# Three rotating slots for the expert blocks in the up projection, with multiplies moved, and a rebalanced final layer norm split between the vector and scalar engines

A Trainium2 kernel in raw Bass, reviewed for correctness before it was run.

## The reference

~~~python
import math
import jax, jax.numpy as jnp
from jax import lax
import numpy as np
D_MODEL = 2048
BATCH = 1
SEQ = 256
DEPTH = 1
A_HEADS = 16
A_HEAD_DIM = 128
A_PATTERNS = ((128, 1), (512, 4), (2048, 16))
A_BLOCK = 128
A_WIDTH = A_HEADS * A_HEAD_DIM
B_HEADS = 16
Q_LORA = 512
KV_LORA = 512
QK_NOPE = 128
QK_ROPE = 64
V_HEAD = 128
ROPE_THETA = 10000.0
Q_BLOCK = 128
N_KEYS = 128
N_EXPERTS = N_KEYS * N_KEYS
PEER_HEADS = 8
PEER_QDIM = 256
PEER_TOPK = 16
PEER_CHUNK = 128
LN_EPS = 1e-5
RMS_EPS = 1e-6
ALPHA = (2.0 * DEPTH) ** 0.25
BETA = (8.0 * DEPTH) ** -0.25
NEG = -1e30
IN_SIZES = (A_WIDTH, A_WIDTH, A_WIDTH, Q_LORA, KV_LORA, QK_ROPE, 2 * D_MODEL)
IN_WIDTH = sum(IN_SIZES)
IN_SPLITS = tuple(int(v) for v in np.cumsum(IN_SIZES)[:-1])
kernel_name = 'hybrid_dilated_mla_peer_deepnorm'
def layer_norm(x, g, b):
    xf = x.astype(jnp.float32)
    mu = jnp.mean(xf, axis=-1, keepdims=True)
    var = jnp.mean(jnp.square(xf - mu), axis=-1, keepdims=True)
    return ((xf - mu) * lax.rsqrt(var + LN_EPS) * g + b).astype(x.dtype)
def rms_norm(x, g):
    xf = x.astype(jnp.float32)
    ms = jnp.mean(jnp.square(xf), axis=-1, keepdims=True)
    return (xf * lax.rsqrt(ms + RMS_EPS) * g).astype(x.dtype)
def apply_rope(t, positions):
    half = t.shape[-1] // 2
    inv_freq = ROPE_THETA ** (-jnp.arange(half, dtype=jnp.float32) / half)
    ang = positions.astype(jnp.float32)[:, None] * inv_freq[None, :]
    cos = jnp.cos(ang)[:, None, :].astype(t.dtype)
    sin = jnp.sin(ang)[:, None, :].astype(t.dtype)
    t1, t2 = t[..., :half], t[..., half:]
    return jnp.concatenate([t1 * cos - t2 * sin, t1 * sin + t2 * cos], axis=-1)
def alibi_slopes(n_heads):
    return jnp.power(2.0, -8.0 * jnp.arange(1, n_heads + 1, dtype=jnp.float32) / n_heads)
def dilated_window_attention(q, k, v, window, dilation, slopes):
    B, S, H, Dh = q.shape
    steps = window // dilation
    L = S // dilation
    nb = -(-L // A_BLOCK)
    Lp = nb * A_BLOCK
    def to_sub(t):
        t = t.reshape(B, L, dilation, H, Dh).transpose(0, 2, 3, 1, 4)
        t = jnp.pad(t, ((0, 0), (0, 0), (0, 0), (0, Lp - L), (0, 0)))
        return t.reshape(B, dilation, H, nb, A_BLOCK, Dh)
    def with_prev(t):
        prev = jnp.pad(t, ((0, 0), (0, 0), (0, 0), (1, 0), (0, 0), (0, 0)))[:, :, :, :-1]
        return jnp.concatenate([prev, t], axis=4)
    qb = to_sub(q)
    kw = with_prev(to_sub(k))
    vw = with_prev(to_sub(v))
    s = jnp.einsum('bdhnqc,bdhnkc->bdhnqk', qb, kw).astype(jnp.float32) * (Dh ** -0.5)
    i = jnp.arange(A_BLOCK)[:, None]
    c = jnp.arange(2 * A_BLOCK)[None, :]
    rel = A_BLOCK + i - c
    band = (rel >= 0) & (rel <= steps)
    blk = jnp.arange(nb)[:, None, None]
    valid = band[None] & (blk * A_BLOCK + c[None] >= A_BLOCK)
    bias = -slopes[:, None, None] * (dilation * rel).astype(jnp.float32)
    logits = jnp.where(valid, s + bias[None, None, :, None], NEG)
    m = jnp.max(logits, axis=-1, keepdims=True)
    p = jnp.exp(logits - m)
    z = jnp.sum(p, axis=-1, keepdims=True)
    o = jnp.einsum('bdhnqk,bdhnkc->bdhnqc', p / z, vw).astype(q.dtype)
    lse = (m + jnp.log(z))[..., 0]
    o = o.reshape(B, dilation, H, Lp, Dh)[:, :, :, :L].transpose(0, 3, 1, 2, 4).reshape(B, S, H, Dh)
    lse = lse.reshape(B, dilation, H, Lp)[:, :, :, :L].transpose(0, 3, 1, 2).reshape(B, S, H)
    return o, lse
def mla_attention(q_nope, q_rope, k_nope, k_rope, v):
    B, S, H, _ = q_nope.shape
    nq = S // Q_BLOCK
    scale = (QK_NOPE + QK_ROPE) ** -0.5
    kpos = jnp.arange(S)
    def block(args):
        qn, qr, start = args
        s = (jnp.einsum('bqhc,bkhc->bhqk', qn, k_nope)
             + jnp.einsum('bqhr,bkr->bhqk', qr, k_rope)).astype(jnp.float32) * scale
        qpos = start + jnp.arange(Q_BLOCK)
        s = jnp.where(kpos[None, :] <= qpos[:, None], s, NEG)
        p = jax.nn.softmax(s, axis=-1)
        return jnp.einsum('bhqk,bkhc->bqhc', p, v).astype(v.dtype)
    qn_b = q_nope.reshape(B, nq, Q_BLOCK, H, QK_NOPE).transpose(1, 0, 2, 3, 4)
    qr_b = q_rope.reshape(B, nq, Q_BLOCK, H, QK_ROPE).transpose(1, 0, 2, 3, 4)
    starts = jnp.arange(nq, dtype=jnp.int32) * Q_BLOCK
    out = lax.map(block, (qn_b, qr_b, starts))
    return out.transpose(1, 0, 2, 3, 4).reshape(B, S, H, V_HEAD)
def peer(x, w_query, sub_keys_1, sub_keys_2, expert_down, expert_up):
    B, S, D = x.shape
    q = (x @ w_query).reshape(B, S, PEER_HEADS, 2, PEER_QDIM // 2)
    s1 = jnp.einsum('bshc,kc->bshk', q[..., 0, :], sub_keys_1).astype(jnp.float32)
    s2 = jnp.einsum('bshc,kc->bshk', q[..., 1, :], sub_keys_2).astype(jnp.float32)
    v1, i1 = lax.top_k(s1, PEER_TOPK)
    v2, i2 = lax.top_k(s2, PEER_TOPK)
    cand_s = (v1[..., :, None] + v2[..., None, :]).reshape(B, S, PEER_HEADS, PEER_TOPK * PEER_TOPK)
    cand_i = (i1[..., :, None] * N_KEYS + i2[..., None, :]).reshape(B, S, PEER_HEADS, PEER_TOPK * PEER_TOPK)
    top_s, pos = lax.top_k(cand_s, PEER_TOPK)
    expert_idx = jnp.take_along_axis(cand_i, pos, axis=-1)
    gates = jax.nn.softmax(top_s, axis=-1)
    T = B * S
    nc = T // PEER_CHUNK
    E = PEER_HEADS * PEER_TOPK
    xc = x.reshape(nc, PEER_CHUNK, D)
    ec = expert_idx.reshape(nc, PEER_CHUNK, E)
    gc = gates.reshape(nc, PEER_CHUNK, E).astype(x.dtype)
    def chunk(args):
        xt, et, gt = args
        u = expert_down[et]
        h = jax.nn.gelu(jnp.einsum('cd,ced->ce', xt, u), approximate=False)
        vv = expert_up[et]
        return jnp.einsum('ce,ced->cd', gt * h, vv)
    y = lax.map(chunk, (xc, ec, gc))
    return y.reshape(B, S, D)
def setup_inputs(seed: int = 0) -> dict:
    key = jax.random.key(seed)
    ks = jax.random.split(key, 24)
    f32 = jnp.float32
    def normal(k, shape, scale):
        return jax.random.normal(k, shape, f32) * scale
    x = normal(ks[0], (BATCH, SEQ, D_MODEL), 1.0)
    in_scale = jnp.concatenate([jnp.ones((2 * A_WIDTH,), f32), jnp.full((A_WIDTH,), BETA, f32),
                                jnp.ones((IN_WIDTH - 3 * A_WIDTH,), f32)])
    w_in = normal(ks[1], (DEPTH, D_MODEL, IN_WIDTH), D_MODEL ** -0.5) * in_scale
    b_gates = normal(ks[2], (DEPTH, 2 * D_MODEL), 0.02)
    a_w_out = normal(ks[3], (DEPTH, A_WIDTH, D_MODEL), A_WIDTH ** -0.5)
    mla_q_norm = 1.0 + normal(ks[4], (DEPTH, Q_LORA), 0.02)
    mla_w_uq = normal(ks[5], (DEPTH, Q_LORA, B_HEADS * (QK_NOPE + QK_ROPE)), Q_LORA ** -0.5)
    mla_kv_norm = 1.0 + normal(ks[6], (DEPTH, KV_LORA), 0.02)
    ukv_scale = jnp.concatenate([jnp.ones((QK_NOPE,), f32), jnp.full((V_HEAD,), BETA, f32)])
    mla_w_ukv = (normal(ks[7], (DEPTH, KV_LORA, B_HEADS, QK_NOPE + V_HEAD), KV_LORA ** -0.5)
                 * ukv_scale).reshape(DEPTH, KV_LORA, B_HEADS * (QK_NOPE + V_HEAD))
    mla_w_out = normal(ks[8], (DEPTH, B_HEADS * V_HEAD, D_MODEL), (B_HEADS * V_HEAD) ** -0.5)
    w_out = normal(ks[9], (DEPTH, D_MODEL, D_MODEL), BETA * D_MODEL ** -0.5)
    ln1_g = 1.0 + normal(ks[10], (DEPTH, D_MODEL), 0.02)
    ln1_b = normal(ks[11], (DEPTH, D_MODEL), 0.02)
    peer_w_query = normal(ks[12], (DEPTH, D_MODEL, PEER_HEADS * PEER_QDIM), D_MODEL ** -0.5)
    peer_sub_keys_1 = normal(ks[13], (DEPTH, N_KEYS, PEER_QDIM // 2), (PEER_QDIM // 2) ** -0.5)
    peer_sub_keys_2 = normal(ks[14], (DEPTH, N_KEYS, PEER_QDIM // 2), (PEER_QDIM // 2) ** -0.5)
    peer_expert_down = normal(ks[15], (DEPTH, N_EXPERTS, D_MODEL), D_MODEL ** -0.5)
    peer_expert_up = normal(ks[16], (DEPTH, N_EXPERTS, D_MODEL), BETA)
    ln2_g = 1.0 + normal(ks[17], (DEPTH, D_MODEL), 0.02)
    ln2_b = normal(ks[18], (DEPTH, D_MODEL), 0.02)
    return {'x': x, 'w_in': w_in, 'b_gates': b_gates, 'a_w_out': a_w_out,
            'mla_q_norm': mla_q_norm, 'mla_w_uq': mla_w_uq, 'mla_kv_norm': mla_kv_norm,
            'mla_w_ukv': mla_w_ukv, 'mla_w_out': mla_w_out, 'w_out': w_out,
            'ln1_g': ln1_g, 'ln1_b': ln1_b, 'peer_w_query': peer_w_query,
            'peer_sub_keys_1': peer_sub_keys_1, 'peer_sub_keys_2': peer_sub_keys_2,
            'peer_expert_down': peer_expert_down, 'peer_expert_up': peer_expert_up,
            'ln2_g': ln2_g, 'ln2_b': ln2_b}
def reference(x, w_in, b_gates, a_w_out, mla_q_norm, mla_w_uq, mla_kv_norm, mla_w_ukv,
              mla_w_out, w_out, ln1_g, ln1_b, peer_w_query, peer_sub_keys_1, peer_sub_keys_2,
              peer_expert_down, peer_expert_up, ln2_g, ln2_b):
    B, S, D = x.shape
    positions = jnp.arange(S, dtype=jnp.int32)
    slopes = alibi_slopes(A_HEADS)
    h = x
    for l in range(DEPTH):
        proj = h @ w_in[l]
        qa, ka, va, cq, ckv, kr, gate_pre = jnp.split(proj, IN_SPLITS, axis=-1)
        gates = jax.nn.sigmoid(gate_pre + b_gates[l])
        g_a, g_b = gates[..., :D_MODEL], gates[..., D_MODEL:]
        qa = qa.reshape(B, S, A_HEADS, A_HEAD_DIM)
        ka = ka.reshape(B, S, A_HEADS, A_HEAD_DIM)
        va = va.reshape(B, S, A_HEADS, A_HEAD_DIM)
        outs, lses = [], []
        for window, dilation in A_PATTERNS:
            o_g, lse_g = dilated_window_attention(qa, ka, va, window, dilation, slopes)
            outs.append(o_g)
            lses.append(lse_g)
        w_pat = jax.nn.softmax(jnp.stack(lses, axis=0), axis=0).astype(h.dtype)
        y_a = jnp.einsum('gbsh,gbshc->bshc', w_pat, jnp.stack(outs, axis=0)).reshape(B, S, A_WIDTH)
        y_a = y_a @ a_w_out[l]
        cq = rms_norm(cq, mla_q_norm[l])
        q_b = (cq @ mla_w_uq[l]).reshape(B, S, B_HEADS, QK_NOPE + QK_ROPE)
        q_nope = q_b[..., :QK_NOPE]
        q_rope = apply_rope(q_b[..., QK_NOPE:], positions)
        ckv = rms_norm(ckv, mla_kv_norm[l])
        kv = (ckv @ mla_w_ukv[l]).reshape(B, S, B_HEADS, QK_NOPE + V_HEAD)
        k_nope, v_b = kv[..., :QK_NOPE], kv[..., QK_NOPE:]
        k_rope = apply_rope(kr[:, :, None, :], positions)[:, :, 0]
        y_b = mla_attention(q_nope, q_rope, k_nope, k_rope, v_b).reshape(B, S, B_HEADS * V_HEAD)
        y_b = y_b @ mla_w_out[l]
        mix = (g_a * y_a + g_b * y_b) @ w_out[l]
        h = layer_norm(ALPHA * h + mix, ln1_g[l], ln1_b[l])
        y_p = peer(h, peer_w_query[l], peer_sub_keys_1[l], peer_sub_keys_2[l],
                   peer_expert_down[l], peer_expert_up[l])
        h = layer_norm(ALPHA * h + y_p, ln2_g[l], ln2_b[l])
    return h
_drawn_inputs = setup_inputs
def setup_inputs(seed=0):
    import zlib
    import numpy as np
    out = dict(_drawn_inputs(seed))
    spreads = {}
    factors = {'b_gates': 8.0, 'mla_q_norm': 8.0, 'mla_kv_norm': 8.0, 'ln2_g': 2.827, 'ln2_b': 2.842}
    for name, (base, spread) in spreads.items():
        noise = np.random.default_rng([zlib.crc32(name.encode()), seed]).standard_normal(out[name].shape)
        drawn = base * np.exp(spread * noise) if base else spread * noise
        out[name] = __import__('jax').numpy.asarray(drawn.astype(out[name].dtype))
    for name, factor in factors.items():
        out[name] = (out[name] * factor).astype(out[name].dtype)
    return out
~~~

## The kernel before

This version passed the check below.

Parts that the change does not touch are left out, as marked.

~~~python
import math
from contextlib import ExitStack
import numpy as np
import concourse.bass as bass
from concourse import mybir
F32 = mybir.dt.float32
F32R = mybir.dt.float32r
U32 = mybir.dt.uint32
ALU = mybir.AluOpType
ACT = mybir.ActivationFunctionType
AX_X = mybir.AxisListType.X
P = 128
T = 256
TT = T // P
D = 2048
KD = D // P
HEADS = 16
LORA = 512
KL = LORA // P
ROPE = 64
NOPE = 128
NKEYS = 128
PEER_HEADS = 8
TOPK = 16
SLOTS = PEER_HEADS * TOPK
LN_EPS = 1e-5
RMS_EPS = 1e-6
ALPHA = 2.0 ** 0.25
NEG = -1e30
SCALE_A = 128 ** -0.5
SCALE_B = (NOPE + ROPE) ** -0.5
PATTERNS = ((128, 1), (512, 4), (2048, 16))
T_QKVG = 0
T_LAT = T_QKVG + 4 * HEADS
T_GB = T_LAT + 2 * KL + 1
T_MLA = T_GB + KD
T_MO = T_MLA + 2 * HEADS
T_WO = T_MO + KD
T_WQ = T_WO + KD
T_DN = T_WQ + KD
T_UP = T_DN + NKEYS
N_TILES = T_UP + NKEYS
HALF = 1024
WARM = 10
WIDE = 384
UNITS = PEER_HEADS * TT
BLANKS = NKEYS // 4
ROUTED = 16
DENSE = T - ROUTED
ROUTED_AT = P - ROUTED
GROUPS = P // ROUTED
COLUMNS = SLOTS // GROUPS
ROW_BUFS = 4
FIRST_UNITS = [(1, h) for h in range(5)]
LATER_UNITS = [(1, 5), (0, 0), (1, 6), (0, 1), (1, 7)] + [(0, h) for h in range(2, 8)]
FETCH_AT = [0, 12, 24, 36, 48, 64, 77, 86, 96, 104, 109, 112, 117, 121, 124, 128]
DOT_TILES = [52, 58, 64, 70, 76, 82] + list(range(85, 105, 2))
GELU_TILES = [89, 97, 105]
GELU_COLS = [slice(0, 8), slice(8, 12), slice(12, 16)]
UNIT_AT = [0] + [5 * u - 4 if u < 8 else 36 + 6 * (u - 8) for u in range(1, UNITS)] + [84]
C_D, C_NA, C_NB, C_C = 0, 384, 768, 1152
C_ROPE = 1536
C_ID = C_ROPE + T
C_ONE = C_ID + P
C_IOTA = C_ONE + P
C_SLOPE = C_IOTA + TOPK
C_TOKEN = C_SLOPE + HEADS
N_CONST = C_TOKEN + 16
C_SIN = N_CONST
S_BG, S_QN, S_KN, S_G1, S_B1 = 0, 2 * KD, 2 * KD + KL, 2 * KD + 2 * KL, 3 * KD + 2 * KL
S_G2, S_B2, S_SEL = 4 * KD + 2 * KL, 5 * KD + 2 * KL, 6 * KD + 2 * KL
N_SMALL = S_SEL + ROUTED
BLOCKS = NKEYS // 4
PASS = NKEYS // 2
KEPT, SLOTS_M = 6, 21
RESIDENT = SLOTS_M - 2
USES = list(range(BLOCKS)) + [BLOCKS - 2, BLOCKS - 1] + list(range(BLOCKS - 2))
USE_SLOT = [b if b < RESIDENT else RESIDENT + b % 2 for b in range(BLOCKS)] + [RESIDENT, RESIDENT + 1] + list(range(RESIDENT)) + [
    RESIDENT, RESIDENT + 1] + list(range(BLOCKS - RESIDENT - 4))
MULT_USES = list(range(BLOCKS)) + list(range(BLOCKS + SLOTS_M, 2 * BLOCKS))
MULT_AT = [2 * u - 2 for u in range(BLOCKS)] + [2 * (BLOCKS + 8 + 2 * j) for j in range(BLOCKS - SLOTS_M)]
X_AT = [2 * (BLOCKS + 3) + 3 * c for c in range(COLUMNS)]
class Tile:
    def __init__(self, const, i=0, step=0):
        self.const, self.i, self.step = const, i, step
        self.par = const % 2
        self.n = i * step + const if step else const
        self.pair = i * (step // 2) + const // 2 if step else const // 2
    def next(self):
        return Tile(self.const + 1, self.i, self.step)
    def half(self, hf):
        return self.n * 2 + hf
    def slot(self, hf):
        return 2 * self.par + hf
class Chain:
    def __init__(self, eng, sem):
        self.eng, self.sem, self.base, self.k = eng, sem, 0, 0
    def link(self, ins):
        ins.then_inc(self.sem, 1)
        self.k += 1
        self.eng.wait_ge(self.sem, self.base + self.k)
    def enter(self, i, per, first=0):
        self.outer = self.base + self.k
        self.per = per
        self.base, self.k = i * per + (self.outer - first * per), 0
# ... lines 106 to 108 left out
def build(nc, stream, x_t, const_in, small_in, keys_t, rows_dram, up_rows, y_out, a_dram, g_dram):
    ctx = ExitStack()
    def sb(name, shape, dt=F32, stack=ctx):
        return stack.enter_context(nc.sbuf_tensor(name, shape, dt))
    def sem(name):
        return ctx.enter_context(nc.semaphore(name))
# ... lines 115 to 119 left out
    w_lo = [(w_first, w_second)[s % 2][:, 1, s // 2, :] for s in range(4)]
    small = sb("small", [P, N_SMALL])
    stat = sb("stat", [P, 16])
    carrier = sb("carrier", [P, 16])
# ... lines 124 to 129 left out
    a_hi, a_lo = a_all[:, :, 0:T], a_all[:, :, T:2 * T]
    res = sb("res", [P, KD, T])
    cst = sb("cst", [P, N_CONST])
    sb("gap_b", [P, 80])
# ... lines 134 to 151 left out
    peer_mem = ExitStack()
    keep = sb("keep", [P, KEPT, 4, DENSE], F32, peer_mem)
    routed = sb("routed", [P, 3, COLUMNS], U32, peer_mem)
    u_b = sb("u_b", [P, COLUMNS], F32, peer_mem)
# ... lines 156 to 192 left out
    ps = ctx.enter_context(nc.psum_tensor("ps", [P, 8 * 512], F32))
# ... lines 194 to 210 left out
    cn_ready, c_hi_r, c_lo_r, kr_ready, rope_q = sem("cn_ready"), sem("c_hi_r"), sem("c_lo_r"), sem("kr_ready"), sem("rope_q")
    mix_f, mix_hi, mix_lo = sem("mix_f"), sem("mix_hi"), sem("mix_lo")
    r_hi_r, r_lo_r, cols_hi, cols_lo = sem("r_hi_r"), sem("r_lo_r"), sem("cols_hi"), sem("cols_lo")
    csum_ready, gain_ready, q_ready, q_scaled, q_done = (
        sem("csum_ready"), sem("gain_ready"), sem("q_ready"), sem("q_scaled"), sem("q_done"))
    r_ready, mean_ready, cen_ready, csq_ready, cvar_ready = sem("r_ready"), sem("mean_ready"), sem("cen_ready"), sem("csq_ready"), sem("cvar_ready")
    h1_ready, h1_hi, h1_lo = sem("h1_ready"), sem("h1_hi"), sem("h1_lo")
    sc_mm, sc_ready, ht_mm, ht_ready = sem("sc_mm"), sem("sc_ready"), sem("ht_mm"), sem("ht_ready")
    a_out = [sem("a_out0"), sem("a_out1")]
    top_ready, gexp_ready, slots_ready = sem("top_ready"), sem("gexp_ready"), sem("slots_ready")
    warm_ready = sem("warm_ready")
    blank_ready, g_zero, g_put = sem("blank_ready"), sem("g_zero"), [sem("g_put0"), sem("g_put1")]
    pad_ready = sem("pad_ready")
    rows_in, routed_in, row_in = sem("rows_in"), sem("routed_in"), [sem(f"row_in{b}") for b in range(ROW_BUFS)]
    part_ready, gelu_done = sem("part_ready"), sem("gelu_done")
    dot_ready, ub_gelu, vb_ready = sem("dot_ready"), sem("ub_gelu"), sem("vb_ready")
    ag_in = [sem("ag_in0"), sem("ag_in1")]
    m_ready, mhi_ready, mlo_ready, y_ready = sem("m_ready"), sem("mhi_ready"), sem("mlo_ready"), sem("y_ready")
    hsum_ready, hsum_mm, shift_ready, res_ready = sem("hsum_ready"), sem("hsum_mm"), sem("shift_ready"), sem("res_ready")
    hi_out, low_out, low_added = sem("hi_out"), sem("low_out"), sem("low_added")
    xrow_in, x_ready, x_mm, x_out = [sem("xrow_in0"), sem("xrow_in1")], sem("x_ready"), sem("x_mm"), sem("x_out")
    sq1_ready, half_sums = sem("sq1_ready"), sem("half_sums")
    z_ready, zs_ready, zsq_ready = sem("z_ready"), sem("zs_ready"), sem("zsq_ready")
    zsum_mm, zsq_mm, nmean_ready, msq_ready, yvar_ready = sem("zsum_mm"), sem("zsq_mm"), sem("nmean_ready"), sem("msq_ready"), sem("yvar_ready")
    sd_ready, w_ready, out_ready, y_done = sem("sd_ready"), sem("w_ready"), sem("out_ready"), sem("y_done")
    dve_step = sem("dve_step")
    row_buf = [m.rearrange("p k t -> p (k t)")[:, D * b:D * b + D] for m in (qp,) for b in range(2)] + [row_mem[:], row_fourth[:]]
    def list_col(k, h):
        return k % GROUPS, 2 * h + k // GROUPS
    h1_row = row_mem
    r_sq = keep.rearrange("p b j t -> p (b j t)")[:, 0:4 * HALF].rearrange("p (q n) -> p q n", q=4)
    sc_flat = sc.rearrange("p t s n -> p (t s n)")
    g_in = sc_flat[:, 0:8 * DENSE].rearrange("p (b j t) -> p b j t", b=2, j=4)
    late = [m.rearrange("p (b j t) -> p b j t", j=4, t=DENSE) for m in (
        row_mem[:, 0:8 * DENSE], sc_flat[:, 8 * DENSE:16 * DENSE])]
    m_slot = [m[:, b] for m, n in zip([keep, late_a] + late + [more], (KEPT, 8, 2, 2, 3)) for b in range(n)]
    low_s = h_rows[:, 0:8 * DENSE].rearrange("p (c t) -> p c t", c=8)
    x_acc = h_rows
    qp_flat = qp.rearrange("p k t -> p (k t)")
    sq_early, sq_s = qp[:, 0:8, :], qp[:, 8:16, :]
    hsum = row_mem[:, 0:T]
    end_s = row_mem.rearrange("p (n t) -> p n t", t=T)
    zsum_s, sqsum_s, mean_s, msq_s, rstd_s = (end_s[:, n, :] for n in range(5))
    bank = [ps[:, 512 * c:512 * c + 512] for c in range(8)]
    banks = ps.rearrange("p (c n) -> p c n", c=8)
    q_s, k_s, qr_s = head[:, 0, :], head[:, 1, :], head[:, 3, :]
    v_s = head[:, 2, :].rearrange("p (b n) -> p b n", b=TT)
    g_view = g_dram.rearrange("(n j) p t -> n p j t", j=4)
    g_cell = g_dram.rearrange("e p (t o) -> (e p t) o", o=1)
# ... lines 260 to 270 left out
    def q_part(b):
        return {7: range(0, 3), 16: range(15, 16)}.get(b, range(2 * b - 13, 2 * b - 11) if 8 <= b < 12 else range(b - 1, b) if 12 <= b < 16 else ())
    block = ctx.enter_context(nc.Block())
    HALVES_FREE = 4
    @block.sync
    def _(sp):
        def x_part(q):
            sp.dma_start(res[:, 4 * q:4 * q + 4, :], x_t[:, 4 * q:4 * q + 4, :]).then_inc(x_in[q], 16)
        for s in range(2):
            x_part(s)
            sp.dma_start(raw[:, s, :], stream[s]).then_inc(raw_in[s], 16)
        for q in range(2, 4):
            x_part(q)
        for s in range(2, 4):
            sp.wait_ge(lo_ready, s + 1)
            sp.dma_start(raw[:, s, :], stream[s]).then_inc(raw_in[s], 16)
        with sp.Fori(1, N_TILES // 2) as i:
            for s in range(4):
                sp.wait_ge(lo_ready, i * 4 + (s + 1))
                sp.dma_start(raw[:, s, :], stream[i * 4 + s]).then_inc(raw_in[s], 16)
        for s in range(2 * (N_TILES % 2)):
            h = N_TILES // 2 * 4 + s
            sp.wait_ge(lo_ready, h + 1)
            sp.dma_start(raw[:, s, :], stream[h]).then_inc(raw_in[s], 16)
        for k0, k1 in ((0, 4), (4, 8), (8, 12), (12, 14), (14, 16)):
            sp.wait_ge(out_ready, k1)
            sp.dma_start(y_out[:, k0:k1, :], res[:, k0:k1, :]).then_inc(y_done, 16)
        sp.wait_ge(y_done, 16 * 5)
    @block.gpsimd
    def _(pool):
        pool.wait_ge(x_in[3], 16)
        pool.dma_start(small[:], small_in).then_inc(par_in, 16)
        pool.dma_start(cst[:], const_in[:, 0:N_CONST]).then_inc(par_in2, 16)
        pool.dma_start(sin_s[:], const_in[:, C_SIN:C_SIN + T]).then_inc(sin_in, 16)
        pool.memset(blank, 0.0).then_inc(blank_ready, 1)
        pool.wait_ge(blank_ready, 1)
        for n in range(BLANKS):
            pool.wait_ge(lo_ready, HALVES_FREE + 4 * n + 8)
            pool.dma_start(g_view[n], blank.rearrange("p (o t) -> p o t", o=1).to_broadcast([P, 4, T])).then_inc(g_zero, 16)
        pool.memset(kr_s[ROPE:P, :], 0.0).then_inc(pad_ready, 1)
        pool.memset(kr_odd[0:ROPE, :], 0.0).then_inc(pad_ready, 1)
        pool.wait_ge(mix_lo, KD)
        pool.dma_start(keys[:], keys_t).then_inc(keys_in, 16)
        for k in range(KD):
            pool.wait_ge(h1_lo, k + 1)
            ins = pool.tensor_scalar(res[:, k, :], res[:, k, :], small[:, S_B1 + k:S_B1 + k + 1], None, ALU.add)
            ins.then_inc(h1_ready, 1)
        def load(k):
            u, b = MULT_USES[k], k % 2
            if k >= 2:
                pool.wait_ge(m_ready, k - 1)
            if KEPT <= k < KEPT + 8:
                pool.wait_ge(half_used, Tile(T_UP).half(0) + HALVES_FREE)
            earlier = [v for v in range(u) if USE_SLOT[v] == USE_SLOT[u]]
            if earlier:
                pool.wait_ge(mlo_ready, 2 * earlier[-1] + 2)
            pool.dma_start(g_in[:, b], g_view[USES[u]][:, :, 0:DENSE]).then_inc(ag_in[b], 16)
            if USES[u] >= KEPT:
                pool.dma_start(m_slot[USE_SLOT[u]], a_dram[USES[u]]).then_inc(ag_in[b], 16)
        def x_fetch(c):
            if c >= 2:
# ... lines 332 to 374 left out
        for b in range(2):
            pool.wait_ge(a_out[b], (BLOCKS - KEPT) // 2 * 16 + 16)
        for k in range(2, BLOCKS):
            load(k)
        pool.wait_ge(dot_ready, COLUMNS)
        late_loads = [(MULT_AT[k - 2], k) for k in range(BLOCKS, len(MULT_USES))]
        late_rows = [(X_AT[c - 2] if c >= 2 else 0, BLOCKS * 4 + c) for c in range(COLUMNS)]
        for _, e in sorted(late_loads + late_rows):
            if e < BLOCKS * 4:
                load(e)
            else:
                x_fetch(e - BLOCKS * 4)
    @block.scalar
    def _(act):
# ... lines 389 to 410 left out
        for q in range(4):
            act.wait_ge(x_in[q], 16)
            act.activation(a_hi[:, 4 * q:4 * q + 4, :], res[:, 4 * q:4 * q + 4, :], ACT.Copy).then_inc(x_hi, 1)
            if q < 2:
                hi(Tile(0), (q,))
# ... lines 416 to 418 left out
        def head_a(h, first):
# ... lines 420 to 440 left out
            done(t)
            act.activation(gate_a[:, h, :], acc[t.par][:, 0:T], ACT.Identity, bias=small[:, one(h)]).then_inc(acc_free[t.par], 1)
            v_copy(h)
        head_a(0, True)
# ... lines 445 to 474 left out
        def gates(i, b, first):
# ... lines 476 to 482 left out
            act.activation(gate_b[:, one(i * 2 + b), :], acc[t.par][:, 0:T].rearrange("p (o t) -> p o t", o=1), ACT.Sigmoid,
                           bias=small[:, one(i * 2 + (KD + b))]).then_inc(acc_free[t.par], 1)
        for i in range(2):
            for b in range(2):
# ... lines 487 to 490 left out
        def head_b(i, odd, first):
# ... lines 492 to 498 left out
            A = acc[t.par]
# ... lines 500 to 534 left out
        act.wait_ge(g_zero, 16 * BLANKS)
        act.activation(r_hi[:, :, T:T + 1], small[:, S_G1:S_G1 + KD].rearrange("p (k o) -> p k o", o=1), ACT.Copy)
        act.activation(r_hi[:, :, T + 1:T + 2], small[:, S_B1:S_B1 + KD].rearrange("p (k o) -> p k o", o=1), ACT.Copy).then_inc(cols_hi, 1)
        with act.Fori(0, KD // 2) as i:
            for b in range(2):
                t = Tile(T_WO + b, i, 2)
                hi(t.next())
                act.wait_ge(acc_free[t.par], t.pair + 2)
                act.activation(r_hi[:, one(i * 2 + b), 0:T], res[:, one(i * 2 + b), :], ACT.Copy,
                               scale=small[:, one(i * 2 + (S_G1 + b))]).then_inc(r_hi_r, 1)
        def square(q):
            act.wait_ge(cen_ready, q + 1)
            act.activation(r_sq[:, q, :].rearrange("p (a t) -> p a t", a=4), res[:, 4 * q:4 * q + 4, :], ACT.Square).then_inc(csq_ready, 1)
        def gains(b):
            t = Tile(T_WQ + b)
            done(t)
            act.activation(gain[:, b, :], acc[t.par][:, T:T + 2], ACT.Copy).then_inc(gain_ready, 1)
        def h1_high(k):
            act.wait_ge(u_ready, k + 1)
            act.activation(a_all[:, k, 0:DENSE], res[:, k, 0:DENSE], ACT.Identity,
                           bias=small[:, S_B1 + k:S_B1 + k + 1]).then_inc(h1_hi, 1)
        def q_shift(j):
            act.wait_ge(q_scaled, j + 1)
# ... lines 558 to 587 left out
        def m_high(q):
# ... lines 589 to 591 left out
            if q >= 2:
                done(Tile(T_UP + q - 2))
            act.activation(m_two[:, j:j + 2, 0:DENSE], m_slot[USE_SLOT[u]][:, j:j + 2, :], ACT.Copy).then_inc(mhi_ready, 1)
        def copy_low(n):
            t = Tile(T_DN + n)
            done(t)
            act.activation(part[:, t.par, :], acc[t.par][:, DENSE:2 * DENSE], ACT.Copy).then_inc(part_ready, 1)
        def gelu(n):
            b = n // 4 % 2
            t = Tile(T_DN + n)
            act.wait_ge(acc_free[t.par], t.pair + 2)
            if n // 4 < KEPT:
                act.activation(keep[:, n // 4, n % 4, :], part[:, t.par, :], ACT.Gelu).then_inc(gelu_done, 1)
                return
            if n % 4 == 0:
                act.wait_ge(a_out[b], (n // 4 - KEPT) // 2 * 16 + 16)
            act.activation(act4[:, b, n % 4, :], part[:, t.par, :], ACT.Gelu).then_inc(gelu_done, 1)
            if n % 4 == 3:
# ... lines 610 to 630 left out
            if n == NKEYS - 1:
                m_high(0)
            copy_low(n)
        gelu(NKEYS - 1)
        for q in range(2 * PASS):
            if q + 1 < 2 * PASS:
                hi(Tile(T_UP + q + 1))
                m_high(q + 1)
            if q == PASS - 1:
                for c in range(8):
                    act.wait_ge(y_ready, c + 1) if c < 7 else done(Tile(T_UP + q))
                    act.activation(low_s[:, c, :], bank[c][:, DENSE:2 * DENSE], ACT.Copy).then_inc(low_out, 1)
            if q == 2 * PASS - 6:
                act.wait_ge(x_out, 8)
                act.activation(sq_early, res[:, 0:8, :], ACT.Square).then_inc(sq1_ready, 1)
        act.wait_ge(eps_ok, 1)
        act.activation(stat[:, 4:5], stat[:, 14:15], ACT.Sqrt)
        for c in range(8):
            act.wait_ge(z_ready, c + 1)
            act.activation(sq_s[:, c, :], res[:, 8 + c, :], ACT.Square).then_inc(zsq_ready, 1)
        act.wait_ge(nmean_ready, 1)
        act.activation(msq_s, mean_s, ACT.Square).then_inc(msq_ready, 1)
        act.wait_ge(yvar_ready, 1)
        act.activation(rstd_s, rstd_s, ACT.Sqrt, bias=stat[:, 14:15]).then_inc(sd_ready, 1)
        for k in range(KD):
            act.wait_ge(w_ready, k // 4 + 1 if k < 12 else 4 + (k - 12) // 2)
            act.activation(res[:, k, :], res[:, k, :], ACT.Identity, scale=small[:, S_G2 + k:S_G2 + k + 1],
                           bias=small[:, S_B2 + k:S_B2 + k + 1]).then_inc(out_ready, 1)
    @block.vector
    def _(dve):
        ch = Chain(dve, dve_step)
        link = ch.link
        dve.sem_inc(lo_ready, HALVES_FREE)
        dve.sem_inc(o_lo, 1)
        def lo(t, halves=(0, 1)):
            for hf in halves:
                s = t.slot(hf)
                dve.wait_ge(hi_ready, t.half(hf) + 1)
                dve.tensor_tensor(w_lo[s], raw[:, s, :], w_hi[s].bitcast(F32), ALU.subtract).then_inc(lo_ready, 1)
        def done(t):
            dve.wait_ge(half_used, t.half(1) + 1 + HALVES_FREE)
        def softmax(a, dilated, h):
            dve.wait_ge(s_ready, a + 1)
            if dilated:
                link(dve.scalar_tensor_tensor(out=logit[:], in0=col(C_D, 384), scalar=cst[:, bass.ds(h + C_SLOPE, 1)],
                                              in1=col(C_NA, 384), op0=ALU.mult, op1=ALU.add))
                link(dve.scalar_tensor_tensor(out=logit[:], in0=ps_s[:, 0:384], scalar=SCALE_A, in1=logit[:],
                                              op0=ALU.mult, op1=ALU.add))
            else:
                link(dve.scalar_tensor_tensor(out=logit[:], in0=ps_s[:, 0:384], scalar=SCALE_B, in1=col(C_NB, 384),
                                              op0=ALU.mult, op1=ALU.add))
            dve.tensor_reduce(stat[:, 0:1], logit[:, 0:128], AX_X, ALU.max, negate=True)
            dve.tensor_reduce(stat[:, 1:2], logit[:, 128:384], AX_X, ALU.max, negate=True).then_inc(max_ready, 1)
            dve.wait_ge(p_ready, a + 1)
            if dilated:
                dve.scalar_tensor_tensor(out=logit[:, 0:128], in0=logit[:, 0:128], scalar=1.0, in1=col(C_C, 128),
                                         op0=ALU.mult, op1=ALU.mult, accum_out=stat[:, 2:3])
                link(dve.scalar_tensor_tensor(out=logit[:, 128:384], in0=logit[:, 128:384], scalar=1.0, in1=col(C_C + 128, 256),
                                              op0=ALU.mult, op1=ALU.mult, accum_out=stat[:, 3:4]))
            link(dve.reciprocal(stat[:, 12:14], stat[:, 2:4]))
            dve.tensor_scalar(logit[:, 0:128], logit[:, 0:128], stat[:, 12:13], None, ALU.mult)
            dve.tensor_scalar(logit[:, 128:384], logit[:, 128:384], stat[:, 13:14], None, ALU.mult).then_inc(pn_ready, 1)
# ... lines 693 to 697 left out
        for q in range(4):
            dve.wait_ge(x_hi, q + 1)
            dve.tensor_tensor(a_lo[:, 4 * q:4 * q + 4, :], res[:, 4 * q:4 * q + 4, :], a_hi[:, 4 * q:4 * q + 4, :].bitcast(F32),
                              ALU.subtract).then_inc(x_lo, 1)
            if q < 2:
# ... lines 703 to 741 left out
        def norm_inverse(c):
            dve.wait_ge(std_ready, c + 1)
            link(dve.reciprocal(rstd[c], rstd[c]))
        def norm_apply(c):
            for m in range(KL):
                ins = dve.scalar_tensor_tensor(out=lat[:, KL * c + m, :], in0=lat[:, KL * c + m, :],
                                               scalar=small[:, S_QN + KL * c + m:S_QN + KL * c + m + 1], in1=rstd[c],
                                               op0=ALU.mult, op1=ALU.mult)
            ins.then_inc(cn_ready, 1)
# ... lines 751 to 824 left out
        dve.wait_ge(cols_hi, 1)
        for c, at in enumerate((S_G1, S_B1)):
            ins = dve.tensor_tensor(r_lo[:, :, T + c:T + c + 1], small[:, at:at + KD].rearrange("p (k o) -> p k o", o=1),
                                    r_hi[:, :, T + c:T + c + 1].bitcast(F32), ALU.subtract)
        ins.then_inc(cols_lo, 1)
        with dve.Fori(0, KD // 2) as i:
            for b in range(2):
                t = Tile(T_WO + b, i, 2)
                lo(t.next())
                done(t)
                dve.scalar_tensor_tensor(out=res[:, i * 2 + b, :], in0=res[:, i * 2 + b, :], scalar=ALPHA, in1=acc[t.par][:, 0:T],
                                         op0=ALU.mult, op1=ALU.add).then_inc(acc_free[t.par], 1)
                dve.wait_ge(acc_free[t.par], t.pair + 2)
                dve.tensor_tensor(run[:, b, :], run[:, b, :], res[:, i * 2 + b, :], ALU.add).then_inc(sum_ready, 1)
                dve.wait_ge(r_hi_r, i * 2 + (b + 1))
                dve.scalar_tensor_tensor(out=r_lo[:, one(i * 2 + b), 0:T], in0=res[:, one(i * 2 + b), :],
                                         scalar=small[:, one(i * 2 + (S_G1 + b))], in1=r_hi[:, one(i * 2 + b), 0:T].bitcast(F32),
                                         op0=ALU.mult, op1=ALU.subtract).then_inc(r_lo_r, 1)
        def center(q):
            s = slice(4 * q, 4 * q + 4)
            dve.tensor_tensor(res[:, s, :], res[:, s, :], n_mean[:].rearrange("p (a t) -> p a t", a=1).to_broadcast([P, 4, T]),
# ... lines 846 to 919 left out
        def next8_at(lists):
            own_wait()
            for v, ix, src, rest in lists:
                ins = dve.max_index(out=ix[:, 8:16], in_max=v[:, 8:16], in_values=rest)
            link(ins)
        def own_wait():
            dve.memset(carrier[:, 0:1], 0.0)
# ... lines 927 to 929 left out
        def key_lists(h, tt):
            link(dve.tensor_copy(cand[:].rearrange("p (s n) -> p s n", s=2), sc[:, tt, 2 * h:2 * h + 2, :]))
        def pair_list():
            link(dve.tensor_tensor(cand[:].rearrange("p (a b) -> p a b", b=TOPK), rows(val[:, 0, :]), cols(val[:, 1, :]), ALU.add))
        def top_score():
            dve.tensor_scalar(stat[:, 4:5], val[:, 2, 0:1], -1.0, None, ALU.mult).then_inc(top_ready, 1)
        four = [P, 2, TOPK, TOPK]
        def expert_picks():
            dve.tensor_scalar(idx2[:, 0, :], idx[:, 2, :], 4, None, ALU.logical_shift_right)
            link(dve.tensor_scalar(idx2[:, 1, :], idx[:, 2, :], 15, None, ALU.bitwise_and))
            dve.tensor_copy(idx_f[:, 0:2, :], idx[:, 0:2, :])
            link(dve.tensor_copy(idx_f[:, 2:4, :], idx2[:]))
            link(dve.tensor_tensor(pick[:], idx_f[:, 2:4, :].rearrange("p s (a o) -> p s a o", o=1).to_broadcast(four),
                                   iota[:, 0:TOPK].rearrange("p (s o b) -> p s o b", s=1, o=1).to_broadcast(four), ALU.is_equal))
        def by_group(v):
            return v.rearrange("p (f j) -> p f j", f=TOPK // GROUPS)
        def top_experts(u, h, tt):
            def to(n):
                return lists[:, tt, n, :, 2 * h:2 * h + 2].rearrange("p j f -> p f j")
            link(dve.tensor_tensor(pick[:], pick[:], idx_f[:, 0:2, :].rearrange("p s (o b) -> p s o b", o=1).to_broadcast(four),
                                   ALU.mult))
            link(dve.tensor_reduce(slot[:], pick[:], AX_X, ALU.add))
            if tt:
                dve.scalar_tensor_tensor(out=to(0), in0=by_group(slot[:, 0, :]), scalar=float(NKEYS), in1=by_group(slot[:, 1, :]),
                                         op0=ALU.mult, op1=ALU.add)
            link(dve.tensor_scalar(slot[:, 0, :], slot[:, 0, :], float(T), col(C_TOKEN + tt, 1), ALU.mult, ALU.add))
            dve.wait_ge(gexp_ready, u + 1)
            link(dve.reciprocal(stat[:, 15:16], stat[:, 5:6]))
            dve.scalar_tensor_tensor(out=to(1), in0=by_group(slot[:, 1, :]), scalar=float(T * NKEYS), in1=by_group(slot[:, 0, :]),
                                     op0=ALU.mult, op1=ALU.add)
# ... lines 960 to 988 left out
        for n in range(1, NKEYS - 1):
# ... lines 990 to 1025 left out
            if n in (NKEYS - 18, NKEYS - 15):
                t0 = P * (n != NKEYS - 18)
                dve.wait_ge(h1_ready, KD)
                dve.tensor_reduce(hsum[:, t0:t0 + P], res[:, :, t0:t0 + P].rearrange("p k t -> p t k"), AX_X, ALU.add).then_inc(hsum_ready, 1)
        in_count = [0, 0]
        def m_mult(k):
            u, b = MULT_USES[k], k % 2
            if u < KEPT:
                dve.wait_ge(gelu_done, 4 * u + 4)
            in_count[b] += 32 if USES[u] >= KEPT else 16
            dve.wait_ge(ag_in[b], in_count[b])
            a = m_slot[USE_SLOT[u]]
            dve.tensor_tensor(a, a, g_in[:, b], ALU.mult).then_inc(m_ready, 1)
        def m_low(q):
            u, j = q // 2, 2 * (q % 2)
            dve.wait_ge(mhi_ready, q + 1)
            dve.tensor_tensor(m_two[:, j:j + 2, DENSE:2 * DENSE], m_slot[USE_SLOT[u]][:, j:j + 2, :],
                              m_two[:, j:j + 2, 0:DENSE].bitcast(F32), ALU.subtract).then_inc(mlo_ready, 1)
        def scale_res(q):
            dve.wait_ge(shift_ready, 1)
            dve.scalar_tensor_tensor(out=res[:, 4 * q:4 * q + 4, :], in0=res[:, 4 * q:4 * q + 4, :], scalar=ALPHA,
                                     in1=shift.rearrange("p (a t) -> p a t", a=1).to_broadcast([P, 4, T]),
                                     op0=ALU.mult, op1=ALU.add).then_inc(res_ready, 1)
# ... lines 1049 to 1063 left out
        for q in range(2 * PASS):
            if q in MULT_AT:
                m_mult(MULT_AT.index(q))
            if q + 1 < 2 * PASS:
                lo(Tile(T_UP + q + 1))
# ... lines 1069 to 1071 left out
            if q == PASS - 1:
                dve.wait_ge(res_ready, 4)
                for c in range(8):
                    dve.wait_ge(low_out, c + 1)
                    dve.tensor_tensor(res[:, c, 0:DENSE], bank[c][:, 0:DENSE], res[:, c, 0:DENSE], ALU.add).then_inc(hi_out, 1)
            if q == PASS + 1:
                dve.wait_ge(low_out, 8)
                dve.wait_ge(hi_out, 8)
                dve.tensor_tensor(res[:, 0:8, 0:DENSE], res[:, 0:8, 0:DENSE], low_s, ALU.add).then_inc(low_added, 1)
            if q in X_AT:
                x_add(X_AT.index(q))
            if q == 2 * PASS - 9:
                for c in range(8):
                    dve.wait_ge(x_mm, c + 1)
                    both = res.rearrange("p (a c) t -> p c a t", a=2)[:, c, :, DENSE:T]
                    dve.tensor_tensor(both, bank[c][:, 480:512].rearrange("p (a t) -> p a t", a=2), both, ALU.add).then_inc(x_out, 1)
            if q == 2 * PASS - 6:
                dve.wait_ge(x_out, 8)
                dve.tensor_reduce(zsum_s, res[:, 0:8, :].rearrange("p k t -> p t k"), AX_X, ALU.add).then_inc(zs_ready, 1)
            if q == 2 * PASS - 5:
                dve.wait_ge(sq1_ready, 1)
                dve.tensor_reduce(sqsum_s, sq_early.rearrange("p k t -> p t k"), AX_X, ALU.add).then_inc(half_sums, 1)
        for c in range(8):
            z = res[:, 8 + c, 0:DENSE]
            dve.wait_ge(y_ready, 8 + c)
            link(dve.tensor_tensor(z, bank[c][:, DENSE:2 * DENSE], z, ALU.add))
            dve.tensor_tensor(z, bank[c][:, 0:DENSE], z, ALU.add).then_inc(z_ready, 1)
            if c < 4:
                dve.wait_ge(z_ready, c + 1)
                dve.wait_ge(zs_ready, c + 1)
                dve.tensor_tensor(zsum_s, zsum_s, res[:, 8 + c, :], ALU.add).then_inc(zs_ready, 1)
        def over_chunks(v, n):
            return v.rearrange("p (a t) -> p a t", a=1).to_broadcast([P, n, T])
        def center(k, n):
            return dve.tensor_tensor(res[:, k:k + n, :], res[:, k:k + n, :], over_chunks(mean_s, n), ALU.add)
        def normal(k, n):
            dve.tensor_tensor(res[:, k:k + n, :], res[:, k:k + n, :], over_chunks(rstd_s, n), ALU.mult).then_inc(w_ready, 1)
        dve.wait_ge(zsum_mm, 1)
        dve.tensor_scalar(mean_s, bank[0][:, 0:T], -1.0 / D, None, ALU.mult).then_inc(nmean_ready, 1)
        dve.wait_ge(nmean_ready, 1)
        center(0, 4)
        dve.wait_ge(zsq_mm, 1)
        dve.wait_ge(msq_ready, 1)
        dve.scalar_tensor_tensor(out=rstd_s, in0=bank[1][:, 0:T], scalar=1.0 / D, in1=msq_s, op0=ALU.mult,
                                 op1=ALU.subtract).then_inc(yvar_ready, 1)
        center(4, 4)
        dve.wait_ge(sd_ready, 1)
        link(dve.reciprocal(rstd_s, rstd_s))
        normal(0, 4)
        center(8, 4)
        normal(4, 4)
        link(center(12, 4))
        normal(8, 4)
        normal(12, 2)
        normal(14, 2)
    @block.tensor
    def _(pe):
        pe.sem_inc(half_used, HALVES_FREE)
        def half_ready(t, hf):
            pe.wait_ge(lo_ready, t.half(hf) + 1 + HALVES_FREE)
        def three(out, w_slot, c0, cn, act_h, act_l, first, last):
            wh, wl = w_hi[w_slot][:, c0:c0 + cn], w_lo[w_slot][:, c0:c0 + cn]
            for q, (w, a) in enumerate(((wh, act_h), (wh, act_l), (wl, act_h))):
                ins = pe.matmul(out, w, a, start=first and q == 0, stop=last and q == 2)
            return ins
        def full(t, ah, al, before=None, n=T):
            pe.wait_ge(acc_free[t.par], t.pair + 1)
            for hf in range(2):
                half_ready(t, hf)
                for k in range(KD // 2):
                    kk = hf * (KD // 2) + k
                    if before is not None and kk in before:
                        before[kk]()
                    ins = three(acc[t.par][:, 0:n], t.slot(hf), P * k, P, ah[:, kk, 0:n], al[:, kk, 0:n], kk == 0, kk == KD - 1)
                ins.then_inc(half_used, 1)
        def up_proj(t, odd):
            A = acc[t.par]
            pe.wait_ge(acc_free[t.par], t.pair + 1)
            half_ready(t, 0)
# ... lines 1151 to 1164 left out
        def scores(rope, odd=0):
            for o, q0, k1 in ((0, 0, 128), (128, 128, 256)):
                ins = pe.matmul(ps_s[:, o:o + k1], q_s[:, q0:q0 + P], k_s[:, 0:k1], start=True, stop=not rope)
                if rope:
                    ins = pe.matmul(ps_s[:, o:o + k1], qr_s[:, q0:q0 + P], (kr_s, kr_odd)[odd][:, 0:k1], start=False, stop=True)
            ins.then_inc(s_ready, 1)
        def transposes(a):
# ... lines 1172 to 1184 left out
        def products(t, hf, ks, of, first=False, last=False):
            A = acc[t.par][:, 0:T]
            for k in ks:
                w = slice(P * (k % (KD // 2)), P * (k % (KD // 2)) + P)
                wh, wl = w_hi[t.slot(hf)][:, w], w_lo[t.slot(hf)][:, w]
                for q, (weight, x) in enumerate(((wh, a_hi), (wh, a_lo), (wl, a_hi))):
                    if q in of:
                        ins = pe.matmul(A, weight, x[:, k, :], start=first and k == ks[0] and q == of[0],
# ... lines 1193 to 1494 left out
def _stream(w_in, a_w_out, mla_w_uq, mla_w_ukv, mla_w_out, w_out, w_query, down, up):
# ... lines 1496 to 1500 left out
    rope = _columns(np.tile(w_in[:, 3 * width + 2 * LORA:-2 * D], 2))
# ... lines 1502 to 1515 left out
def kernel(**inputs):
# ... lines 1517 to 1519 left out
    arrays = {
# ... lines 1521 to 1525 left out
        "small_in": np.ascontiguousarray(np.concatenate([
            v[n].reshape(-1, P) for n in ("b_gates", "mla_q_norm", "mla_kv_norm", "ln1_g", "ln1_b", "ln2_g", "ln2_b")] + [
            np.tile(np.eye(ROUTED, dtype=np.float32), (1, GROUPS))]).T),
# ... lines 1529 to 1533 left out
    args = [nc.dram_tensor(n, a.shape, mybir.dt.from_np(a.dtype), kind="ExternalInput").ap() for n, a in arrays.items()]
    args.append(nc.dram_tensor("y_out", (P, KD, T), F32, kind="ExternalOutput").ap())
    args.append(nc.dram_tensor("a_dram", (NKEYS // 4, P, 4, DENSE), F32).ap())
    args.append(nc.dram_tensor("g_dram", (NKEYS, P, T), F32).ap())
# ... lines 1538 to 1541 left out
~~~

## The change

The up projection keeps 21 slots of gated activations, but now rotates three of them instead of two. A block's load then has more time before its multiply, and each first-pass multiply moves to one tile before its first use. In the closing layer norm, most of the mean subtraction moves into the wait for the sum of squares. The scalar engine applies gain and bias to the first twelve chunks, and the vector engine finishes the last four itself, so that both engines end together and four output DMAs suffice.

~~~diff
--- before.py
+++ after.py
@@ -71,15 +71,16 @@
 S_G2, S_B2, S_SEL = 4 * KD + 2 * KL, 5 * KD + 2 * KL, 6 * KD + 2 * KL
 N_SMALL = S_SEL + ROUTED
 BLOCKS = NKEYS // 4
 PASS = NKEYS // 2
-KEPT, SLOTS_M = 6, 21
-RESIDENT = SLOTS_M - 2
-USES = list(range(BLOCKS)) + [BLOCKS - 2, BLOCKS - 1] + list(range(BLOCKS - 2))
-USE_SLOT = [b if b < RESIDENT else RESIDENT + b % 2 for b in range(BLOCKS)] + [RESIDENT, RESIDENT + 1] + list(range(RESIDENT)) + [
-    RESIDENT, RESIDENT + 1] + list(range(BLOCKS - RESIDENT - 4))
+KEPT, SLOTS_M, TEMPS = 6, 21, 3
+RESIDENT = SLOTS_M - TEMPS
+USES = list(range(BLOCKS)) + list(range(BLOCKS - TEMPS, BLOCKS)) + list(range(BLOCKS - TEMPS))
+FIRST_SLOT = [b if b < RESIDENT else RESIDENT + (b - RESIDENT) % TEMPS for b in range(BLOCKS)]
+USE_SLOT = FIRST_SLOT + FIRST_SLOT[-TEMPS:] + list(range(RESIDENT))
+USE_SLOT += (FIRST_SLOT[-TEMPS:] + list(range(RESIDENT)))[:BLOCKS - SLOTS_M]
 MULT_USES = list(range(BLOCKS)) + list(range(BLOCKS + SLOTS_M, 2 * BLOCKS))
-MULT_AT = [2 * u - 2 for u in range(BLOCKS)] + [2 * (BLOCKS + 8 + 2 * j) for j in range(BLOCKS - SLOTS_M)]
+MULT_AT = [2 * u - 1 for u in range(BLOCKS)] + [2 * BLOCKS + 14 + 4 * j for j in range(BLOCKS - SLOTS_M)]
 X_AT = [2 * (BLOCKS + 3) + 3 * c for c in range(COLUMNS)]
 class Tile:
     def __init__(self, const, i=0, step=0):
         self.const, self.i, self.step = const, i, step
@@ -231,9 +232,10 @@
     xrow_in, x_ready, x_mm, x_out = [sem("xrow_in0"), sem("xrow_in1")], sem("x_ready"), sem("x_mm"), sem("x_out")
     sq1_ready, half_sums = sem("sq1_ready"), sem("half_sums")
     z_ready, zs_ready, zsq_ready = sem("z_ready"), sem("zs_ready"), sem("zsq_ready")
     zsum_mm, zsq_mm, nmean_ready, msq_ready, yvar_ready = sem("zsum_mm"), sem("zsq_mm"), sem("nmean_ready"), sem("msq_ready"), sem("yvar_ready")
-    sd_ready, w_ready, out_ready, y_done = sem("sd_ready"), sem("w_ready"), sem("out_ready"), sem("y_done")
+    sd_ready, rstd_ready, last_ready, w_ready, out_ready, y_done = (
+        sem("sd_ready"), sem("rstd_ready"), sem("last_ready"), sem("w_ready"), sem("out_ready"), sem("y_done"))
     dve_step = sem("dve_step")
     row_buf = [m.rearrange("p k t -> p (k t)")[:, D * b:D * b + D] for m in (qp,) for b in range(2)] + [row_mem[:], row_fourth[:]]
     def list_col(k, h):
         return k % GROUPS, 2 * h + k // GROUPS
@@ -291,12 +293,12 @@
         for s in range(2 * (N_TILES % 2)):
             h = N_TILES // 2 * 4 + s
             sp.wait_ge(lo_ready, h + 1)
             sp.dma_start(raw[:, s, :], stream[h]).then_inc(raw_in[s], 16)
-        for k0, k1 in ((0, 4), (4, 8), (8, 12), (12, 14), (14, 16)):
-            sp.wait_ge(out_ready, k1)
+        for k0, k1 in ((0, 4), (4, 8), (8, 12), (12, 16)):
+            sp.wait_ge(out_ready, k1) if k1 < KD else sp.wait_ge(last_ready, 4)
             sp.dma_start(y_out[:, k0:k1, :], res[:, k0:k1, :]).then_inc(y_done, 16)
-        sp.wait_ge(y_done, 16 * 5)
+        sp.wait_ge(y_done, 16 * 4)
     @block.gpsimd
     def _(pool):
         pool.wait_ge(x_in[3], 16)
         pool.dma_start(small[:], small_in).then_inc(par_in, 16)
@@ -651,10 +653,10 @@
         act.wait_ge(nmean_ready, 1)
         act.activation(msq_s, mean_s, ACT.Square).then_inc(msq_ready, 1)
         act.wait_ge(yvar_ready, 1)
         act.activation(rstd_s, rstd_s, ACT.Sqrt, bias=stat[:, 14:15]).then_inc(sd_ready, 1)
-        for k in range(KD):
-            act.wait_ge(w_ready, k // 4 + 1 if k < 12 else 4 + (k - 12) // 2)
+        for k in range(12):
+            act.wait_ge(w_ready, next(n for n, end in enumerate((2, 4, 8, 12), 1) if k < end))
             act.activation(res[:, k, :], res[:, k, :], ACT.Identity, scale=small[:, S_G2 + k:S_G2 + k + 1],
                            bias=small[:, S_B2 + k:S_B2 + k + 1]).then_inc(out_ready, 1)
     @block.vector
     def _(dve):
@@ -1108,23 +1110,27 @@
             dve.tensor_tensor(res[:, k:k + n, :], res[:, k:k + n, :], over_chunks(rstd_s, n), ALU.mult).then_inc(w_ready, 1)
         dve.wait_ge(zsum_mm, 1)
         dve.tensor_scalar(mean_s, bank[0][:, 0:T], -1.0 / D, None, ALU.mult).then_inc(nmean_ready, 1)
         dve.wait_ge(nmean_ready, 1)
-        center(0, 4)
+        center(0, 6)
+        center(6, 6)
         dve.wait_ge(zsq_mm, 1)
         dve.wait_ge(msq_ready, 1)
         dve.scalar_tensor_tensor(out=rstd_s, in0=bank[1][:, 0:T], scalar=1.0 / D, in1=msq_s, op0=ALU.mult,
                                  op1=ALU.subtract).then_inc(yvar_ready, 1)
-        center(4, 4)
+        center(12, 4)
         dve.wait_ge(sd_ready, 1)
-        link(dve.reciprocal(rstd_s, rstd_s))
-        normal(0, 4)
-        center(8, 4)
+        dve.reciprocal(rstd_s, rstd_s).then_inc(rstd_ready, 1)
+        dve.wait_ge(rstd_ready, 1)
+        normal(0, 2)
+        normal(2, 2)
         normal(4, 4)
-        link(center(12, 4))
         normal(8, 4)
-        normal(12, 2)
-        normal(14, 2)
+        normal(12, 4)
+        dve.wait_ge(w_ready, 5)
+        for k in range(12, KD):
+            dve.tensor_scalar(res[:, k, :], res[:, k, :], small[:, S_G2 + k:S_G2 + k + 1], small[:, S_B2 + k:S_B2 + k + 1],
+                              ALU.mult, ALU.add).then_inc(last_ready, 1)
     @block.tensor
     def _(pe):
         pe.sem_inc(half_used, HALVES_FREE)
         def half_ready(t, hf):
~~~

## The check

The check is the build for the chip, then a run in the instruction-level simulator with its race detector on. The run must end, and the outputs must be finite and agree with the reference within bounds. The ways it can end:

A. it passes
B. a data race: two accesses to the same memory (SBUF, PSUM or DRAM) that nothing orders, a PSUM bank conflict among them
C. a semaphore race: a wait that different increments can meet, or an increment or clear that is not ordered with a wait and can change what the wait sees
D. deadlock or hang: instructions wait on each other for ever, whether the build finds the cycle, the simulator stops, or the run times out
E. NaN or inf turns up in an output or on the way
F. wrong values: finite, but they differ from the reference by more than the check allows
G. a read of memory that was never written or still holds another tile's data, or an access out of bounds
H. the build refuses the kernel: no space, an operand or instruction that the hardware rules do not allow, or a check of the builder such as low-precision accumulation
I. the chip stops the program with an error

## The review, before the run

**Slot tables.**
- `RESIDENT` is 18. `FIRST_SLOT` sends blocks 18, 19, 20, 21 to slots 18, 19, 20, 18, and blocks 29, 30, 31 to 20, 18, 19.
- Uses 32–34 are blocks 29–31 in slots 20, 18, 19. Uses 35–52 are blocks 0–17 in their own slots. Uses 53–63 are blocks 18–28 in slots 20, 18, 19, 0..7.
- Both lists have 64 entries and agree with each other. The late blocks are all at least `KEPT`, so the increments of 32 match `in_count`.
- The stream builder is not shown. It has to follow `USES` for the second pass, as it had to before.

**Slot reuse.**
- `pool.wait_ge(mlo_ready, 2 * earlier[-1] + 2)` follows the new table by itself. Load 21 waits for 38, which `m_low(37)` gives.
- Load 32 (use 53, slot 20) waits for 66, after use 32. Load 42 (slot 7) waits for 86, after use 42.
- `g_in` is guarded by `m_ready >= k - 1`.

**Deadlock.**
- `m_mult(u)` now runs at q = 2u−1, ahead of the `lo` of that trip. The `m_low(q + 1)` that must follow is in lines left out.
- Its load needs `m_mult(u-2)` at q = 2u−5 and `m_low(2u-5)` at q = 2u−6, both earlier.
- The late multiplies fall at 78, 82, …, 118, before uses at q = 106…126. The sorted Pool order of loads and row fetches never waits on a later DVE trip.
- Index 0 stays outside the loop (−1, formerly −2).

**Aliases.** `end_s` lies in slots 14 and 15. Their last uses are 49 and 50, finished by q = 101, and `zsum_s` is written at q = 122. Safe.

**Tail counts.**
- `w_ready` rises five times, for chunk ends 2, 4, 8, 12, 16. The scalar engine's `next(...)` gives 1, 2, 3, 4.
- DVE waits for 5 before its `tensor_scalar` calls. `last_ready` reaches 4, `out_ready` reaches 12, and `y_done` reaches 64. All match.
- `rstd_ready` on the reciprocal also covers `center(12, 4)` and every earlier DVE write.
- The two pointer scalars are both fp32 from `small`, a legal form. The numerics are unchanged up to rounding.

**The least trusted place: `center(6, 6)`.**
- It rewrites `res[:, 6:12, :]` and now stands before `dve.wait_ge(zsq_mm, 1)`.
- The scalar engine reads part of that range in `act.activation(sq_s[:, c, :], res[:, 8 + c, :], ACT.Square).then_inc(zsq_ready, 1)`. For c = 0..3 it reads chunks 8..11.
- At `center(6, 6)` DVE has waited only for `zsum_mm` and its own `nmean_ready`. No shown DVE line waits on `zsq_ready`.
- `z_ready` orders the squares after DVE's additions. It does not order them before a later DVE write.
- Chunks 0–7 are safe, because `sq1_ready` was awaited at q = 123. In the old code only `center(0, 4)` ran this early. Chunks 8–15 were centred after `zsq_mm`, which implies that all squares had been read.
- The Trainium skill's "Trainium Architecture — The Big Picture" says that engines run independently and unsynchronised access to one memory is a hazard. That the squares will usually have finished is therefore no ordering.
- Only the omitted PE code could rescue this, if PE waits for `zsq_ready >= 4` before the matmul that signals `zsum_mm`.
- The length of the new filler hints otherwise. Twelve fp32 chunks take about 3.2 µs on DVE, which suggests that the square sums follow `zsum_mm` as a long separate run.
- In that order, chunks 8–11 have an unordered read by the scalar engine and write by DVE. If the write came first, the variance would also use centred data.

`center(12, 4)` comes after `zsq_mm` and is safe.

Chances: A 38, B 50, C 2, D 3, E 1, F 4, G 1, H 1, I 0.

Forecast: B

## The result

The version failed with a data race.

~~~text
RaceCondition: Single-core race (core 0)
WRITE(res) without proper synchronization with prior op READ(res) which is Activation instruction #1712, but this WRITE is only synchronized with Activation instructions through #1710.
Prior Instruction I-4819 : ACT Activation wait:S[z_ready]>=1 out=[dt.float32@qp_set+2048:[[4096, 128], [1, 256]]] in=[dt.float32@res_set+2048:[[4096, 128], [1, 256]], 0, 1, 0] func=ActivationFunctionType.Square  update:S[zsq_ready]++1
Current Instruction I-8503 : DVE TensorTensor out=[dt.float32@res_set+1536:[[4096, 128], [1, 1536]]] in=[dt.float32@res_set+1536:[[4096, 128], [1, 1536]], dt.float32@row_mem_set+512:[[2048, 128], [0, 6], [1, 256]]] op=AluOpType.add 
~~~

## The repair

A later version passed the same check. Against the failing version:

~~~diff
--- before.py
+++ after.py
@@ -1105,20 +1105,21 @@
         def over_chunks(v, n):
             return v.rearrange("p (a t) -> p a t", a=1).to_broadcast([P, n, T])
         def center(k, n):
             return dve.tensor_tensor(res[:, k:k + n, :], res[:, k:k + n, :], over_chunks(mean_s, n), ALU.add)
         def normal(k, n):
             dve.tensor_tensor(res[:, k:k + n, :], res[:, k:k + n, :], over_chunks(rstd_s, n), ALU.mult).then_inc(w_ready, 1)
         dve.wait_ge(zsum_mm, 1)
         dve.tensor_scalar(mean_s, bank[0][:, 0:T], -1.0 / D, None, ALU.mult).then_inc(nmean_ready, 1)
         dve.wait_ge(nmean_ready, 1)
-        center(0, 6)
-        center(6, 6)
+        center(0, 8)
+        dve.wait_ge(zsq_ready, 4)
+        center(8, 4)
         dve.wait_ge(zsq_mm, 1)
         dve.wait_ge(msq_ready, 1)
         dve.scalar_tensor_tensor(out=rstd_s, in0=bank[1][:, 0:T], scalar=1.0 / D, in1=msq_s, op0=ALU.mult,
                                  op1=ALU.subtract).then_inc(yvar_ready, 1)
         center(12, 4)
         dve.wait_ge(sd_ready, 1)
         dve.reciprocal(rstd_s, rstd_s).then_inc(rstd_ready, 1)
         dve.wait_ge(rstd_ready, 1)
         normal(0, 2)
~~~

## Why

**The fault.** `center(6, 6)` executes `dve.tensor_tensor(res[:, k:k + n, :], ...)` with k = 6 and n = 6, so it overwrites chunks 6 to 11 of `res`. The scalar engine reads chunks 8 to 15 in `act.activation(sq_s[:, c, :], res[:, 8 + c, :], ACT.Square).then_inc(zsq_ready, 1)`. For c = 0 to 3 it therefore reads chunks 8 to 11, which the new call overwrites.

**The message, decoded.**
- A chunk is 256 elements. The write starts at `res_set+1536`, which is chunk 6, and spans 1536 elements, which is six chunks. Its second input is `row_mem_set+512`, which is `end_s` row 2, that is `mean_s`. This is `center(6, 6)`.
- The prior read is at `res_set+2048`, which is chunk 8. It waits for `z_ready` at 1 and increments `zsq_ready`. This is the square with c = 0.
- The checker says that the write is ordered only after scalar-engine instructions through #1710, while the square is #1712.

**Why nothing orders them.** Before this write, the tail of the vector engine waits for `zsum_mm` and for its own `nmean_ready`. No scalar-engine line in the code shown increments either. `z_ready` runs the other way: it holds the square back until the vector engine's addition is done. The message also settles the point that omitted tensor-engine code had left open: `zsum_mm` does not imply that even the first of these squares has been read.

**Why the earlier version passed.** Only `center(0, 4)` ran before `dve.wait_ge(zsq_mm, 1)`. Chunks 8 to 15 were centred after that wait, and the pass is consistent with `zsq_mm` following all eight squares.

**The repair.** The deciding line is `dve.wait_ge(zsq_ready, 4)` in front of `center(8, 4)`. In the code shown, only the square loop increments `zsq_ready`, in the order of c, so a count of 4 means that chunks 8 to 11 have been read. This is a real ordering, not a way of silencing the check.

The new split into `center(0, 8)` and `center(8, 4)` lets chunks 0 to 7 go ahead of that wait. Their scalar-engine read is the square into `sq_early`, already awaited through `sq1_ready` at q = 2 * PASS - 5. Keeping the 6 and 6 split with the wait between the two calls should also order the accesses (not run). The new split without the wait would still leave chunks 8 to 11 unordered (not run).

The wait closes no cycle. The scalar engine needs `z_ready`, which the vector engine has already raised to 8, and it reaches its `nmean_ready` wait only after the squares.

**What has nothing to do with it.** The repair leaves alone the three rotating slots, `MULT_AT`, `rstd_ready`, `last_ready`, the split of gain and bias and the four output DMAs. They are in the version that passed.

**Not settled.** The tool stopped at c = 0, so whether it would also have reported c = 1 to 3 is not shown. What instruction #1710 is cannot be read off with certainty. No run shows whether the values were disturbed.

## On a chip

It could do harm: if the write came before a square, that square would take centred data, and the variance formed by subtracting the squared mean would be wrong. This rests on the code and on the Trainium skill's "Trainium Architecture — The Big Picture", which says that engines are synchronised only through semaphores. No run on a chip is shown, and the squares may well finish first in practice.

## The review in hindsight

The review was right in both letter and place. The deciding step was to turn `center(6, 6)` into chunks 6 to 11, to turn the squares with c = 0 to 3 into chunks 8 to 11, and then to ask which wait carries a scalar-engine completion. Its sentence "`z_ready` orders the squares after DVE's additions. It does not order them before a later DVE write." is the core of the fault, and the tool named the first of those pairs.

It also kept apart what was safe: chunks 0 to 7 through `sq1_ready`, and `center(12, 4)` after `zsq_mm`. The repair uses exactly that division. The one open point, whether `zsum_mm` might imply the squares, lay in omitted tensor-engine code and was stated as open; the message answered it.

## What to carry to other kernels

When an in-place update is moved ahead of a wait, list the other engines that still read that range and find a wait for each reader's completion in front of the new position. A semaphore that lets the reader start does not show that it has finished. When a range is widened, work out its first and last chunk, because one part may be covered by an older wait and another part not, as with chunks 6 to 7 and 8 to 11 here.
